# A change to a kernel

A Trainium2 kernel in raw Bass. Each change is traced through the code before it is run; then its result is given, and at the end why.

## The inputs

From the reference program:

~~~python
D_MODEL = 1024
BATCH = 1
SEQ = 512
DEPTH = 2
CHUNK = 64
Q_BLOCK = 128
PLE_DIM = 256
MIX_WIDTH = D_MODEL // 2
POOL_WINDOWS = (2, 4, 8, 16)
POOL_GROUPS = len(POOL_WINDOWS)
POOL_GROUP_DIM = MIX_WIDTH // POOL_GROUPS
CONV_WIDTH = 3
ATTN_HEADS = 4
ATTN_HEAD_DIM = MIX_WIDTH // (2 * ATTN_HEADS)
ATTN_V_DIM = 2 * ATTN_HEAD_DIM
ATTN_QK_WIDTH = ATTN_HEADS * 2 * ATTN_HEAD_DIM
ATTN_V_WIDTH = ATTN_HEADS * ATTN_V_DIM
N_BRANCHES = 3
D_IN = 4 * MIX_WIDTH + 2 * ATTN_QK_WIDTH + ATTN_V_WIDTH + N_BRANCHES * D_MODEL
D_FF = 4 * D_MODEL
EPS = 1e-6
NEG_INF = -1e30
GRID_W = 64
CTX_LEN = 256
N_EVEN = (DEPTH + 1) // 2
N_ODD = DEPTH // 2
N_MOD = 6
D_FF_2 = 4 * D_MODEL
HEAD_DIM = D_MODEL // 16
MLA_HEADS = 8
MLA_NOPE = HEAD_DIM
MLA_ROPE = HEAD_DIM // 2
MLA_V = HEAD_DIM
MLA_Q_LORA = 3 * D_MODEL // 8
MLA_KV_LORA = D_MODEL // 4
GQA_HEADS = 8
GQA_KV_HEADS = 2
GQA_DIM = HEAD_DIM
ATTN_IN = sum(ATTN_PARTS)
MIX_WIDTH_2 = MLA_HEADS * MLA_V + GQA_HEADS * GQA_DIM
def setup_inputs(seed=0):
    out = dict(first_inputs(seed))
    for name, value in second_inputs(seed + 1).items():
        if name != "x":
            out[name + "_2"] = value
    return out
def setup_inputs(seed=0):
    import zlib
    import numpy as np
    out = dict(_drawn_inputs(seed))
    spreads = {}
    factors = {'lam_q1': 4.707,
     'lam_q2': 3.337,
     'norm_ple_g': 3.513,
     'ctx_2': 7.004,
     'norm2_g_2': 8.0,
     'a_q_a_g_2': 8.0,
     'a_w_q_b_2': 5.865,
     'a_kv_a_g_2': 8.0,
     'a_q_norm_g_2': 33.458,
     'a_k_norm_g_2': 32.538,
     'h_f_freq_2': 25.332,
     'final_g_2': 2.736,
     'h_w_in_2': 3.159,
     'h_conv_w_2': 3.365,
     'h_conv_b_2': 8.0,
     'h_f_w1_2': 3.28,
     'h_f_w2_2': 3.31,
     'h_f_b2_2': 3.405,
     'h_f_w3_2': 3.234,
     'h_f_b3_2': 7.055,
     'h_f_w4_2': 3.024,
     'h_skip_2': 8.0,
     'h_w_out_2': 3.19}
    for name, (base, spread) in spreads.items():
        noise = np.random.default_rng([zlib.crc32(name.encode()), seed]).standard_normal(out[name].shape)
        drawn = base * np.exp(spread * noise) if base else spread * noise
        out[name] = jnp.asarray(drawn.astype(out[name].dtype))
    for name, factor in factors.items():
        out[name] = (out[name] * factor).astype(out[name].dtype)
    return out
~~~

## The kernel

This version passes the check below. Parts that the changes do not touch are left out, as marked.

~~~python
import math
from contextlib import ExitStack
import numpy as np
import concourse.bass as bass
from concourse import mybir
F32 = mybir.dt.float32
FR = mybir.dt.float32r
ALU = mybir.AluOpType
ACT = mybir.ActivationFunctionType
AXX = mybir.AxisListType.X
S = 512
D = 1024
NC = 256
EPS = 1e-6
RAWN = 2048
RAWS = 2
PLACES = 3
# ... lines 18 to 35 left out
    for name, l, _, k in param_layout():
# ... lines 37 to 63 left out
def tables():
# ... lines 65 to 73 left out
    M = [np.concatenate([np.full((64, S), x), table(f, 8)], 0) for f, x in ((np.cos, 1.0), (np.sin, 0.0))]
    M = [np.concatenate([m, np.zeros((32, S))], 0) for m in M]
# ... lines 76 to 84 left out
    hi, lo = math.log(1e-2) / 0.3, math.log(1e-2) / 1.5
# ... lines 86 to 100 left out
    parts = [x.reshape(4, 128, 17).transpose(1, 0, 2).reshape(128, 68) for x in (f, fh, f - fh)]
# ... lines 102 to 167 left out
    mlp(3, 1, "mlp_w1_2", "mlp_w2_2")
    return out
SHARED = {name: sem for sem, names in {
# ... lines 171 to 178 stand in the diff
        self.value, self.count, self.owner, self.bank, self.place = {}, {}, {}, {}, {}
        self.counted = False
class Lane:
# ... lines 182 to 187 left out
    def then_inc(self, sem, key, by=1):
        at = SHARED.get(sem, sem)
        if self.eng is None:
            n = self.book.count[at] = self.book.count.get(at, 0) + by
            assert (sem, key) not in self.book.value, (sem, key)
            assert at == sem or self.book.owner.setdefault(at, self.name) == self.name, (sem, key)
            self.book.value[sem, key] = n
        else:
            self.ins.then_inc(self.sems[at], by)
        self.sig = (sem, key)
        return self
    def wait_ge(self, sem, key):
        if self.eng is None:
            return
        n, at = self.book.value[sem, key], SHARED.get(sem, sem)
        if self.held.get(at, 0) < n:
            self.eng.wait_ge(self.sems[at], n)
            self.held[at] = n
    def settle(self):
        if self.sig is None:
            self.steps += 1
            self.then_inc(self.name + "_step", self.steps)
        self.wait_ge(*self.sig)
# ... lines 211 to 214 left out
    def activation(self, out, in_, func, **kw):
        return self.put(self.eng and self.eng.activation(out, in_, func, **kw))
    def tensor_tensor(self, out, a, b, op):
        return self.put(self.eng and self.eng.tensor_tensor(out, a, b, op))
    def tensor_scalar(self, out, a, s1, s2, op0, op1=None):
# ... lines 220 to 238 left out
    def take(self, lane, *freed):
        i = self.n % len(self.places)
        for e in self.free[i]:
            lane.wait_ge(*e)
        self.free[i] = freed
        self.n += 1
        return self.places[i]
def allocate(nc, ctx):
    _, NP = param_columns()
    def sb(name, shape, dt=F32):
        return ctx.enter_context(nc.sbuf_tensor(name, shape, dt))
# ... lines 250 to 255 left out
    for name in ("UH", "UL"):
# ... lines 257 to 260 left out
    FA, FB = twice("FA", "FB", [128, 14336])
    Hs, HB = twice("Hs", "HB", [128, 8, S])
    return dict(
        FA=FA, FB=FB, Hs=Hs, HB=HB, **stream,
        raw=sb("raw", [128, RAWS * RAWN]), wh=sb("wh", [128, PLACES * RAWN], FR),
        wl=sb("wl", [128, PLACES * RAWN], FR),
        RH=sb("RH", [128, 8, S], FR), RL=sb("RL", [128, 8, S], FR),
        SC=sb("SC", [128, 4, 528]), PB=sb("PB", [128, 2304]), PR=sb("PR", [128, NP]),
        CO=sb("CO", [128, sum(CWIDTH)]), ST=sb("ST", [128, 8, 8]), MOD=sb("MOD", [128, 2, 48, 2]),
        RQ=sb("RQ", [128, 36]), MC=sb("MC", [128, 32]), XS=sb("XS", [128, 32]), SH=sb("SH", [128, 8, 2], FR),
        PS=ctx.enter_context(nc.psum_tensor("PS", [128, 8 * 512], F32)))
VM, KG, GV, GQ, KM, QM, PT, TM = 0, 3072, 4608, 5376, 7424, 8960, 9984, 13056
TG = QM
# ... lines 274 to 279 stand in the diff
FILL_AT = {n: i for i, n in enumerate([n for n in range(16) if n % 4][:11])}
BLOCKS2 = [(h + x, q) for h in range(0, 16, 2) for q in range(4) for x in range(2)]
STEPS = [(0, 0), (0, 1), (1, 0), (1, 1)]
CHUNKS2 = [(s, 2, q, j) for q in range(4) for s in ("up", "dn") for j in range(4)]
# ... lines 284 to 287 left out
    return ("b_ev", (i, 1)) if BLOCKS2[i][0] >= 8 and i % 2 else ("b_ed", i)
MODS_AT = [{c: i for i, c in enumerate((3, 4, 5, 6, 7, 12, 13, 14) + tuple(range(15, 31)))}, {4 + i: i for i in range(24)}]
HIDDEN_AT = {1 + 2 * n: n for n in range(3)}
# ... lines 291 to 296 stand in the diff
    at, _ = param_columns()
    Hs, UH, UL, raw, wh, wl, RH, RL, FA, SC, PB, PR, CO, ST, MOD, MC, XS, SH, PS = (bufs[n] for n in (
        "Hs", "UH", "UL", "raw", "wh", "wl", "RH", "RL", "FA", "SC", "PB", "PR", "CO", "ST", "MOD", "MC", "XS", "SH", "PS"))
    FB, HB, RQ, UHP, ULP = bufs["FB"], bufs["HB"], bufs["RQ"], bufs["UHP"], bufs["ULP"]
    wall = aps["wall"]
    book = Book()
    index = {x[0]: i for i, x in enumerate(plan)}
    halves_of = [i for i, x in enumerate(plan) if x[4]]
    ring = [i for i in halves_of if plan[i][4] is True]
    place = {i: s for s, i in enumerate(ring)}
    def before(i):
        return place[i] if i in place else place[next(x for x in ring if x > i)]
    co, o = {}, 0
    for n, w in zip(CONSTS, CWIDTH):
# ... lines 311 to 316 left out
    def ps(key, n=512, p=128, o=0):
        b = book.bank[key] if book.counted else 0
        return PS[0:p, 512 * b + o:512 * b + o + n]
# ... lines 320 to 322 left out
    def fa(o, n, p=128):
        return FA[0:p, o:o + n]
    def fat(o, k, n=512):
        return FA[:, o + k * n:o + (k + 1) * n]
    def sc(i, a=16, b=528, p=128):
        return SC[0:p, i, a:b]
# ... lines 329 to 340 left out
    def whole(tag):
        i = index[tag]
        return raw[0:plan[i][2], (i % RAWS) * RAWN:(i % RAWS) * RAWN + plan[i][3]]
    def pair(tag, o, n=128):
        if tag == ("cs",):
            return FB[:, CS + o:CS + o + n], FB[:, CS + 2048 + o:CS + 2048 + o + n]
        if tag == ("ct",):
            return HB[:, o:o + n], HB[:, 2048 + o:2048 + o + n]
        i = index[tag]
        a = (place[i] % PLACES) * RAWN + o
        return (wh[0:plan[i][2], a:a + n], wl[0:plan[i][2], a:a + n])
# ... lines 352 to 360 left out
    def hid(M, k):
        return R(k) if M == 3 else U(k)
# ... lines 363 to 375 left out
        return fa(KM, 512) if n in (2, 5) else SSQ
# ... lines 377 to 405 left out
    X_LAST = {1: ("ao", 0, 7), 2: ("up", 0, 3, 7), 3: ("dn", 0, 3, 7), 4: ("ao", 1, 7), 5: ("up", 1, 3, 7),
              6: ("gv", 0), 7: ("gv", 1), 8: ("up", 2, 3, 7), 9: ("iv", 3, 1, 3)}
# ... lines 408 to 418 left out
    FIRST = {0: ("qk", 0, 0), 1: ("up", 0, 0, 0), 3: ("qk", 1, 0), 4: ("up", 1, 0, 0), 7: ("up", 2, 0, 0), 8: ("hw", 0), 9: ("up", 3, 0, 0)}
    def queries(h):
        x = 512 * (h % 2)
        return ULP[0:96, 2048 + x:2560 + x] if h // 2 % 2 else FA[0:96, QM + x:QM + x + 512]
# ... lines 423 to 428 stand in the diff
        return lambda k: MOD[:, M - 2, 40 + k, 0:1]
    def tensor_program(p):
        spare = list(range(8))
        freed = {b: () for b in range(8)}
        def take(key, *frees, of=range(8), held=False):
            b = next(x for x in spare if x in of)
            spare.remove(b)
            if not held:
                spare.append(b)
            for e in freed[b]:
                p.wait_ge(*e)
            freed[b] = frees
            book.bank[key] = b
            return b
        def release(*keys):
            for key in keys:
                spare.append(book.bank[key])
        def three(out, pair_w, pair_x, start, stop):
            (a, b), (x, y) = pair_w, pair_x
            p.matmul(out, a, x, start, False)
            p.matmul(out, a, y, False, False)
            return p.matmul(out, b, x, False, stop)
        def group(key, out, items):
            n = len(items)
            for i, (w, x, made) in enumerate(items):
                for e in made:
                    p.wait_ge(*e)
                three(out, w, x, i == 0, i == n - 1)
            p.then_inc("sum", key)
        def from_x(tag, keys, frees, n, of=range(8), by_tile=False):
# ... lines 459 to 519 left out
        def square_sums(n):
            take(("ms", n), ("rs", n) if n < 10 else ("ms", n))
            out = ps(("ms", n))
            if n in WHOLE:
                p.wait_ge("ssq", (n, 7))
# ... lines 525 to 528 left out
            p.wait_ge("ssq", (n, 6))
# ... lines 530 to 535 left out
        def last_sums(tiles):
# ... lines 537 to 539 left out
            if first:
                p.wait_ge("ssq", (10, 6))
# ... lines 542 to 558 left out
        def filters(c):
            if c in HIDDEN_AT:
# ... lines 561 to 567 left out
                else:
                    p.wait_ge("w23", 0)
                    p.wait_ge("hid", n - 1)
# ... lines 571 to 573 left out
            if c in SPECTRA_AT:
# ... lines 575 to 577 left out
                for f in range(2):
                    for x in range(2):
                        key = ("fs", s, f, x, par)
                        if t4 % 2 == 0:
                            take(key, ("fs_k" if par else "fs_c", (s, f, x)), held=True)
                        p.wait_ge("f_lo", (s, x, t4))
                        three(ps(key), pair(("cs",), 1024 * x + 256 * t4 + 128 * f), taps(x), t4 % 2 == 0, t4 % 2 == 1)
# ... lines 585 to 594 left out
            if c in TAPS_AT:
# ... lines 596 to 598 left out
                for d in range(2):
                    key = ("ft", s, t4, d)
                    take(key, ("f_tap", (s, t4, d)))
# ... lines 602 to 610 stand in the diff
                    if first:
                        first_x(("up", M, q, j), keys, frees, n)
                    else:
                        from_x(("up", M, q, j), keys, frees, n, by_tile=n in (7, 9) and q == 0 and j == 1)
                    if M == 2:
                        filters(8 * q + j)
                for j in range(4):
                    tag = ("dn", M, q, j)
                    p.wait_ge("w_lo", tag)
                    for m in range(2):
                        key = ("dn", M, q, 2 * j + m)
                        take(key, ("h_dn", (M, q, 2 * j + m)))
                        if (M, q, j, m) == (3, 3, 3, 1):
                            for k in range(8):
                                p.wait_ge("r_lo", (M, q, k))
                                three(ps(key), pair(tag, 256 * k + 128 * m), hid(M, k), k == 0, k == 7)
# ... lines 627 to 629 left out
                            continue
                        group(key, ps(key), [(pair(tag, 256 * k + 128 * m), hid(M, k), [("r_lo", (M, q, k))]) for k in range(8)])
                    if M == 2:
                        filters(8 * q + 4 + j)
        def layer(l):
# ... lines 635 to 682 left out
            p.wait_ge("raw%d" % (index["pw", l] % RAWS), ("pw", l))
            for i in range(4):
# ... lines 685 to 687 left out
                p.matmul(ps(key), whole(("pw", l))[:, 128 * i:128 * i + 128], fat(LM, i), True, True).then_inc("sum", key)
# ... lines 689 to 724 left out
            def fill(f, head=None):
# ... lines 726 to 747 left out
                for m in range(2):
                    key = ("bo", l, br, 2 * j + m)
                    take(key, ("bo_v", (l, br, 2 * j + m)), of=range(7))
                    part = "ya" if br == 0 else "yb"
# ... lines 752 to 815 left out
            group(key + (0,), ps(key + (0,), NC), [(pair(tag, stride * k + o), C(k), [("c_lo", k)]) for k in range(8)])
# ... lines 817 to 827 left out
        def second_attention():
# ... lines 829 to 924 left out
                        group(key, ps(key, w), [(pair(tag, 288 + 128 * k), pairf(768 * k + o, w), [("kv_lo", (i, k))]) for k in range(2)])
# ... lines 926 to 928 left out
                    group(key, ps(key, 512, 96), [(pair(tag, 96 * k, 96), pairf(1536 + 512 * k, 512), [("cq_lo", k)]) for k in range(3)])
# ... lines 930 to 954 left out
            def b_scores(*blocks):
# ... lines 956 to 967 left out
                def part(i, o, w):
                    qa, ka, _, _ = operands(i)
                    b = 1024 * (i % 2)
                    p.matmul(PS[:, b + o:b + o + w], qa, ka[:, o:o + w], True, True)
                    if o:
                        p.then_inc("sum", ("bs", i))
                    elif early_max(i):
                        p.then_inc("sum", ("bh", i))
# ... lines 976 to 1048 left out
        def hyena():
            low, high = range(4), range(4, 8)
            def chunk(j):
                tag = ("hw", j)
                keys = [tag + (m,) for m in range(2)]
# ... lines 1054 to 1080 left out
            def inverse(s, f, of=low):
                p.wait_ge("w_lo", ("ct",))
                for k in range(4):
                    key = ("ib", s, f, k)
                    take(key, ("iv_s", (s, f, k)), of=of)
                    for par in range(2):
                        for x in range(2):
                            p.wait_ge("y_lo" if par == 0 else "y_lo_g", (s, f, x))
# ... lines 1089 to 1092 left out
            def out_part(j, ks):
                p.wait_ge("w_lo", ("ho", j))
                for m in range(2):
# ... lines 1096 to 1098 left out
                    for k in ks:
                        p.wait_ge("ym_lo", k)
# ... lines 1101 to 1165 left out
    def scalar_program(a):
        done = [0]
        two = Turns([0, 1])
        def w_hi(tag, ahead=1):
            while done[0] < len(halves_of) and before(halves_of[done[0]]) <= place[index[tag]] + ahead:
                i = halves_of[done[0]]
                t = plan[i][0]
                a.wait_ge("raw%d" % (i % RAWS), t)
                if t == ("cs",):
                    a.wait_ge("sum", ("bv", 63))
                elif t == ("ct",):
                    a.wait_ge("spill", 0)
# ... lines 1178 to 1185 stand in the diff
            else:
                a.wait_ge("sum", X_LAST[n] if n != 3 or k < 4 else ("pr", 0, 7))
            if n == 7:
# ... lines 1189 to 1191 left out
            a.activation(X(n, k)[0], Hs[:, k, :], ACT.Copy, scale=gain(n, k)).then_inc("e_hi", (n, k))
        def stream(n, k):
# ... lines 1194 to 1196 left out
            if k == 0:
# ... lines 1198 to 1207 left out
                a.activation(SSQ, Hs[:, 0, :], ACT.Square).then_inc("h_sq", (n, 0))
                return
            freed = ("ssq", (n, k)) if k < 7 or n in WHOLE else ("sum", ("ms", n))
            s = book.place["sq", n, k] = two.take(a, freed)
            a.activation(sc(s), Hs[:, k, :], ACT.Square).then_inc("h_sq", (n, k))
# ... lines 1213 to 1217 left out
        def norm_hi(n, second=None, shift=None):
            for k in range(8):
# ... lines 1220 to 1226 left out
                else:
                    a.wait_ge("sum", {0: ("qk", 0, 3), 3: ("qk", 1, 3), 7: ("up", 2, 0, 1), 8: ("hw", 0, 1), 9: ("up", 3, 0, 1)}[n])
                if shift is None:
                    a.activation(X(n, k)[0], scr(("u", n, k)), ACT.Copy).then_inc("u_hi", (n, k))
# ... lines 1231 to 1244 left out
        def filters(c):
            if c in HIDDEN_AT:
# ... lines 1247 to 1252 left out
                a.activation(y, y, ACT.Sin).then_inc("hid", n)
                if n == 2:
                    a.settle()
                    a.activation(FB[:, HID:HID + 512], y, ACT.Copy).then_inc("hid_hi", 0)
            if c in SPECTRA_AT:
                s, t4 = SPECTRA_AT[c]
                if t4 == 1:
                    a.wait_ge("sum", ("fs", s, 1))
                    for f in range(2):
                        if s:
                            a.wait_ge("k_out%d" % f, s - 1)
                        for x in range(2):
                            a.activation(spectrum(f, x)[0], ps(("fs", s, f, x, 0)), ACT.Copy).then_inc("fs_c", (s, f, x))
# ... lines 1266 to 1270 left out
            if c in TAPS_AT:
                s, t4 = TAPS_AT[c]
                before = (s, t4 - 1) if t4 else (s - 1, 3)
                a.wait_ge("f_tap", (s, t4, 1))
                if before[0] < 0:
                    a.wait_ge("r_lo", (2, 0, 1))
                else:
                    a.wait_ge("f_ssq", before)
                    a.wait_ge("sum", ("fs",) + before)
                if t4 == 0 and s:
                    a.wait_ge("sum", ("fn", s - 1))
                a.activation(sc(2) if t4 else FQ, fa(QR, 512), ACT.Square)
                a.activation(sc(3), fa(QR + 512, 512), ACT.Square).then_inc("f_sq", (s, t4))
                if t4 == 0:
                    a.wait_ge("f_qr", s)
                for x in range(2):
                    a.activation(taps(x)[0], fa(QR + 512 * x, 512), ACT.Copy).then_inc("f_hi", (s, x, t4))
# ... lines 1288 to 1294 stand in the diff
                            x = scr(("relu", M, q, k))
                            a.activation(x, x, ACT.Square).then_inc("r_sq", (M, q, k))
                            a.settle()
                        else:
                            if q == 0 and j == 0:
# ... lines 1300 to 1302 left out
                                a.activation(x, x, ACT.Relu, bias=ST[:, 5, k:k + 1]).then_inc("r_relu", (M, q, k))
                            else:
                                a.wait_ge("sum", ("up", M, q, k))
                                s = book.place["relu", M, q, k] = two.take(a, ("r_lo", (M, q, k)))
                                x = sc(s)
                                a.activation(x, ps(("up", M, q, k)), ACT.Relu).then_inc("r_relu", (M, q, k))
                            a.wait_ge("r_sq", (M, q, k))
                        if q:
                            a.wait_ge("sum", ("dn", M, q - 1, 7))
                        else:
                            a.wait_ge("sum", (("wo", 0, 7), ("wo", 1, 7), ("aw", 7), ("ho", 7))[M])
                        a.activation(hid(M, k)[0], x, ACT.Copy).then_inc("r_hi", (M, q, k))
                    if M == 2:
                        filters(8 * q + j)
                    if M < 2 and q == 0 and j == 0:
                        for v in range(2 - M):
# ... lines 1319 to 1324 stand in the diff
                    if M == 2:
                        filters(8 * q + 4 + j)
        def layer(l):
# ... lines 1328 to 1331 left out
            hn = Turns([0, 1, 2, 3], ("u_lo", (n, 6)), ("u_lo_g", (n, 7)))
# ... lines 1333 to 1335 left out
            for k in range(8):
# ... lines 1337 to 1340 left out
                a.activation(sc(s), fat(LQ if k < 4 else LK, k % 4), ACT.Square).then_inc("hn_sq", (l, k))
# ... lines 1342 to 1350 left out
            for t in range(4):
                a.wait_ge("sum", ("v", l, 1, t))
                a.activation(fa(LV + 512 * t, 512), ps(("v", l, t)), ACT.Copy).then_inc("v", (l, t))
            for j in range(2):
                w_hi(("pa", l, j))
                for k in (2 * j, 2 * j + 1):
# ... lines 1357 to 1359 left out
                    a.activation(fat(LM, k), ps(("pa", l, k)), ACT.Copy).then_inc("pa_o", (l, k))
            for j in range(2):
                w_hi(("cx", l, j))
                for k in (2 * j, 2 * j + 1):
                    a.wait_ge("sum", ("cx", l, k))
                    a.activation(fat(LG, k), ps(("cx", l, k)), ACT.Copy).then_inc("cx", (l, k))
            for j in range(2):
                w_hi(("cc", l, j))
            for k in range(4):
# ... lines 1369 to 1371 left out
                a.activation(RH[:, k, :], scr(("ya", l, k)), ACT.Copy).then_inc("part_hi", ("ya", l, k))
# ... lines 1373 to 1389 left out
                    a.activation(PB[:, b:b + nk], ps(("sc", l, i, x), nk), ACT.Exp, bias=st[:, 1:2], scale=RQ[:, c:c + 1],
                                 accum_out=st[:, 2:3]).then_inc("p_exp", (l, i, x))
            def turn(i):
# ... lines 1393 to 1395 left out
                a.activation(sc(s, 16, 16 + nk), ps(("tr", l, i), nk), ACT.Copy).then_inc("p_t", (l, i))
            def out_square(h):
                a.wait_ge("o_x", (l, h))
                s = book.place["osq", l, h] = att.take(a, ("o_n", (l, h)))
                a.activation(sc(s), fat(LQ, h), ACT.Square).then_inc("o_sq", (l, h))
# ... lines 1401 to 1403 left out
            def yc_high(h):
                a.wait_ge("o_n", (l, h))
                a.wait_ge("sum", ("bo", l, 0, 7))
                a.activation(RH[:, h, :], fat(LQ, h), ACT.Copy).then_inc("yc_hi", (l, h))
# ... lines 1408 to 1645 left out
        def om_hi(i):
# ... lines 1647 to 1653 left out
        def hyena():
# ... lines 1655 to 1685 left out
            def signal(s):
                for t4 in range(4):
                    a.wait_ge("sum", ("sg", s, t4))
                    a.wait_ge("sum", ("sv", s - 1, 1, 3) if s else ("dn", 2, 3, 7))
                    a.activation(UH[:, t4, :], ps(("sg", s, t4)), ACT.Copy).then_inc("sg_hi", (s, t4))
            def skip(s):
                od, hf = STEPS[s]
                a.wait_ge("sum", ("sg", s, 3))
                for i in range(4):
                    k = 4 * hf + i
                    a.activation(fat(VV, k), fat(VV, k), ACT.Copy, scale=col("h_skip_2", 0, 8 * od + k)).then_inc("xs", (s, i))
            def butterfly(s, f):
                for x in range(2):
# ... lines 1699 to 1701 left out
                    a.activation(T[x], ps(("sv", s, f, 2 * x)), ACT.Copy).then_inc("bf_c", (s, f, x))
            def products(s, f):
                a.wait_ge("sum", ("iv", s - 1 + f, 1 - f, 3) if (s, f) != (0, 0) else ("dn", 2, 3, 7))
                for i, (e, x) in enumerate((("p_even", Z[1]), ("p_even", Z[3]), ("p_odd", Z[0]), ("p_odd", T[0]))):
                    a.wait_ge(e, (s, f, i % 2))
                    a.activation(UH[:, 4 + i, :], x, ACT.Copy).then_inc("y_hi", (s, f, i))
            def mixed(hf):
                for k in range(4 * hf, 4 * hf + 4):
                    a.wait_ge("vx", (2 + hf, k % 4))
                    a.wait_ge("sum", ("hw", 11, 1))
                    a.activation(RH[:, k, :], fat(VV, k), ACT.Copy).then_inc("ym_hi", k)
# ... lines 1713 to 1762 left out
        w_hi(("up", 2, 0, 0))
        norm_root(7)
        norm_hi(7, ("up", 2, 0, 1), lambda k: MOD[:, 0, 24 + k, 0:1])
# ... lines 1766 to 1770 left out
        w_hi(("up", 3, 0, 0))
        norm_root(9)
        norm_hi(9, ("up", 3, 0, 1), lambda k: MOD[:, 1, 24 + k, 0:1])
        mlp(3, 9)
        norm_root(10)
        for k in (6, 7):
            a.wait_ge(*h_made(10, k))
            a.activation(Hs[:, k, :], Hs[:, k, :], ACT.Copy, scale=col("final_g_2", None, k)).then_inc("fin_g", k)
        a.wait_ge("sum", ("rsb", 10, 1))
        a.activation(SSQ, ps(("rsb", 10, 1)), ACT.Copy).then_inc("fin_r", 0)
    def vector_program(v):
        done = [0]
        pairs = Turns([2, 3])
        def w_lo(tag, ahead=1):
            while done[0] < len(halves_of) and before(halves_of[done[0]]) <= place[index[tag]] + ahead:
                i = halves_of[done[0]]
# ... lines 1787 to 1794 stand in the diff
                v.tensor_scalar(ST[:, 4, 0:4], ps(("ms", n, 0), 4), 1.0 / D, EPS, MUL, ADD)
                v.settle()
                v.wait_ge("sum", ("ms", n))
# ... lines 1798 to 1810 left out
            if n in (2, 5):
                for k in range(2):
                    h, lo = proj(512 * k, 512)
                    v.wait_ge("pp_hi", (n // 3, k))
                    v.tensor_tensor(lo, fa(512 * k, 512), h.bitcast(F32), SUB).then_inc("pp_lo", (n // 3, k))
# ... lines 1816 to 1819 left out
        def projection_low(l, j):
            h, lo = proj(1024, 1024)
            v.wait_ge("pj_hi", (l, j))
            v.tensor_tensor(lo, whole(("pj", l, j)), h.bitcast(F32), SUB).then_inc("pj_lo", (l, j))
        def early_low(n, k):
            v.wait_ge("e_hi", (n, k))
            h, lo = X(n, k)
            v.stt(lo, Hs[:, k, :], gain(n, k), h.bitcast(F32), MUL, SUB).then_inc("e_lo", (n, k))
# ... lines 1828 to 1844 left out
        def norm_low(n, k, shift=None):
            h, lo = X(n, k)
            v.wait_ge("u_hi", (n, k))
            if shift is None:
                v.tensor_tensor(lo, scr(("u", n, k)), h.bitcast(F32), SUB).then_inc("u_lo", (n, k))
            else:
                v.stt(lo, scr(("u", n, k)), shift(k), h.bitcast(F32), ADD, SUB).then_inc("u_lo", (n, k))
        def norm(n):
            rstd_h(n)
            shift = None
            if n >= 6:
                _, l, sec = mod_norm(n)
# ... lines 1857 to 1885 left out
        def phase(n):
# ... lines 1887 to 1890 left out
            v.wait_ge("sum", ("hid", n))
            v.tensor_scalar(y, ps(("hid", n), 512, r), col("h_f_b%d_2" % (n + 1), 0, 0, r), col("h_f_freq_2", 0, n, r),
                            ADD, MUL).then_inc("hid_y", n)
# ... lines 1894 to 1902 left out
            if n == 2:
                v.memset(FB[64:128, HID + 512:HID + 1024].bitcast(F32), 0.0)
                v.wait_ge("hid_hi", 0)
                v.tensor_tensor(FB[0:64, HID + 512:HID + 1024], y[0:64], FB[0:64, HID:HID + 512].bitcast(F32), SUB).then_inc("hid_lo", 0)
# ... lines 1907 to 1922 left out
        def filters(c):
# ... lines 1924 to 1928 left out
            if c in SPECTRA_AT and SPECTRA_AT[c][1] == 3:
                s = SPECTRA_AT[c][0]
                v.wait_ge("sum", ("fs", s, 3))
                for f in range(2):
                    for x in range(2):
                        (ka, kb), odd = spectrum(f, x), ps(("fs", s, f, x, 1))
                        v.wait_ge("fs_c", (s, f, x))
# ... lines 1936 to 1962 left out
        def mlp(M, n):
            gate = gate_of(M)
# ... lines 1965 to 1970 stand in the diff
                            v.wait_ge("sum", ("up", M, q, k))
                            if M < 2:
                                v.wait_ge("rs", n)
                                v.stt(sc(s), ps(("up", M, q, k)), 0.0, rstd(n), MAX, MUL).then_inc("r_x", (M, q, k))
                            else:
                                v.tensor_tensor(sc(s), ps(("up", M, q, k)), rstd(n), MUL).then_inc("r_x", (M, q, k))
                        x = scr(("relu", M, q, k))
                        if M >= 2:
                            v.wait_ge("r_relu", (M, q, k))
                            y = x if q == 0 and j == 0 else ps(("up", M, q, k))
                            v.tensor_tensor(x, y, x, MUL).then_inc("r_sq", (M, q, k))
                        v.wait_ge("r_hi", (M, q, k))
                        h, lo = hid(M, k)
                        v.tensor_tensor(lo, x, h.bitcast(F32), SUB).then_inc("r_lo", (M, q, k))
# ... lines 1985 to 1993 left out
                        modulation(M, MODS_AT[M][c])
                if M == 2 and q == 3:
# ... lines 1996 to 2001 stand in the diff
                            v.wait_ge("h_dn", (M, q - 1, k))
                        add_h("h_dn", (M, q, k), ps(("dn", M, q, k)), k, gate(k) if gate else None)
# ... lines 2004 to 2012 left out
        def layer(l):
# ... lines 2014 to 2083 left out
            for j in range(2):
                w_lo(("cc", l, j))
                for k in (2 * j, 2 * j + 1):
# ... lines 2087 to 2096 left out
                    v.stt(y, sc(x), col("conv_w", l, 8 + k), y, MUL, ADD).then_inc("cv", (l, k))
# ... lines 2098 to 2270 left out
        def context_low():
            for k in range(8):
                h, lo = C(k)
                v.wait_ge("c_hi", k)
                v.stt(lo, fa(PT + NC * k, NC), MOD[:, 0, k, 1:2], h.bitcast(F32), ADD, SUB).then_inc("c_lo", k)
        def second_attention():
# ... lines 2277 to 2281 left out
            def latent(m):
# ... lines 2283 to 2291 left out
                for i in range(2):
                    h, lo = pairf(768 * i + o, w)
# ... lines 2294 to 2310 left out
            def cq_low(m):
                h, lo = pairf(1536 + 512 * m, 512)
# ... lines 2313 to 2403 left out
            def weights(i):
                st, x = ST[:, i % 4, :], PB[:, 768 * (i % 3):768 * (i % 3) + 768]
                v.wait_ge("b_exp", i)
                v.reciprocal(st[:, 3:4], st[:, 2:3])
                v.settle()
                v.tensor_scalar(x, x, st[:, 3:4], None, MUL).then_inc("b_p", i)
# ... lines 2410 to 2451 left out
        def hyena():
# ... lines 2453 to 2479 left out
            def products(s, f):
                even0, odd0, even1, odd1 = (ps(("sv", s, f, i)) for i in range(4))
                k0, k1, k2, k3 = (fat(XX, i) for i in range(4))
                before = (s - 1 + f, 1 - f)
# ... lines 2484 to 2521 left out
                    v.tensor_tensor(UL[:, t, :], Z[1 + 2 * i], UH[:, t, :].bitcast(F32), SUB).then_inc("y_lo", (s, f, i))
# ... lines 2523 to 2542 left out
                v.tensor_tensor(RL[:, k, :], fat(VV, k), RH[:, k, :].bitcast(F32), SUB).then_inc("ym_lo", k)
# ... lines 2544 to 2612 left out
    def gpsimd_program(g):
        def square_sum(n):
            for k in range(1, 8 if n in WHOLE else 7):
# ... lines 2616 to 2618 left out
                g.tensor_tensor(SSQ, SSQ, scr(("sq", n, k)), ADD).then_inc("ssq", (n, k))
        def norm_low(n):
            for k in (1, 3, 5, 7):
                g.wait_ge("u_hi", (n, k))
                g.tensor_tensor(UL[:, k, :], scr(("u", n, k)), UH[:, k, :].bitcast(F32), SUB).then_inc("u_lo_g", (n, k))
        def om_low(k):
            g.wait_ge("om_hi", k)
            g.tensor_tensor(UL[:, k, :], sc(2 + k % 2), UH[:, k, :].bitcast(F32), SUB).then_inc("om_lo_g", k)
# ... lines 2627 to 2677 left out
        def filters(s, t4):
            for x in range(2):
                h, lo = taps(x)
                g.wait_ge("f_hi", (s, x, t4))
                g.tensor_tensor(lo, fa(QR + 512 * x, 512), h.bitcast(F32), SUB).then_inc("f_lo", (s, x, t4))
# ... lines 2683 to 2686 left out
                g.settle()
            g.tensor_tensor(FQ, FQ, sc(3), ADD).then_inc("f_ssq", (s, t4))
        def products(s, f):
# ... lines 2690 to 2695 stand in the diff
                g.wait_ge("bo_v", (l, 1, k))
                g.tensor_tensor(fat(LM, k), fat(LM, k), scr(("gate", l, 1, k)), ADD).then_inc("mg", (l, k))
            square_sum(3 * l + 1)
# ... lines 2699 to 2709 left out
                filters(s, t4)
        square_sum(8)
        for s in range(4):
# ... lines 2713 to 2718 stand in the diff
            g.wait_ge("fin_g", k)
            g.tensor_tensor(Hs[:, k, :], Hs[:, k, :], SSQ, MUL).then_inc("out_g", k)
    def sync_program(s):
        where = {}
        for M in range(2):
            for c, i in MODS_AT[M].items():
                q, j = divmod(c + 1, 8)
                where[("up", M, q, j) if j < 4 else ("dn", M, q, j - 4)] = (M, i)
        def weights(r):
            tag, _, p, n, _, _ = plan[r]
            if r == 1:
                s.wait_ge("ld_x3", 0)
            if r >= RAWS:
# ... lines 2732 to 2737 stand in the diff
                "raw%d" % (r % RAWS), tag, 16)
        def modulation(l, i):
# ... lines 2740 to 2750 left out
        def filter_loads(c):
            if c == 1:
                s.wait_ge("sum", ("bt", 63, 1))
                s.dma_start(PB[0:64, 1536:1728], aps["w23"]).then_inc("w23", 0, 16)
            if c in WEIGHTS_AT:
# ... lines 2756 to 2758 left out
                else:
                    s.wait_ge("sum", ("hid", 0))
# ... lines 2761 to 2824 left out
    block = ctx.enter_context(nc.Block())
    @block.sync
    def _(eng):
        sync_program(Lane("sp", book, eng, sems))
    @block.tensor
    def _(eng):
        tensor_program(Lane("pe", book, eng, sems))
    @block.scalar
    def _(eng):
        scalar_program(Lane("act", book, eng, sems))
    @block.vector
    def _(eng):
        vector_program(Lane("dve", book, eng, sems))
    @block.gpsimd
    def _(eng):
        gpsimd_program(Lane("pool", book, eng, sems))
def kernel(**inputs):
# ... lines 2842 to 2847 left out
    def tiles(a):
        return a.reshape(-1, 128).T
# ... lines 2850 to 2882 left out
    plan = loads()
    offset, n = [], 0
    for _, _, p, w, _, _ in plan:
# ... lines 2886 to 2888 left out
    for off, (_, pieces, p, w, _, _) in zip(offset, plan):
# ... lines 2890 to 2911 left out
~~~

## The check

Each version is built for the chip and then run in the instruction-level simulator with its race detector on. The run must end, and the outputs must be finite and agree with the reference within bounds. A version can fail by a data race, a semaphore race, a deadlock, NaN or inf, wrong values, a read of memory that it has not written, or a refusal by the build. The simulator fills memory that was never written with NaN and refuses most reads of bytes that still belong to an earlier tile.

## Change 1, to the kernel above

~~~diff
--- before.py
+++ after.py
@@ -171,8 +171,11 @@
     "squares": ("hn_sq", "o_sq", "j_sq", "h_sq", "c_sq"),
     "roots": ("hn_rt", "o_rt", "j_rt", "rt"),
     "means": ("hn_ms", "o_ms", "j_ms", "ms"),
-    "highs": ("c_hi", "kv_hi", "cq_hi", "om_hi", "ym_hi", "sg_hi", "y_hi"),
-    "lows": ("c_lo", "kv_lo", "cq_lo", "ym_lo", "sg_lo", "y_lo"),
+    "highs": ("c_hi", "kv_hi", "cq_hi", "om_hi", "ym_hi", "sg_hi", "y_hi", "s_hi", "t_hi"),
+    "lows": ("c_lo", "kv_lo", "cq_lo", "ym_lo", "sg_lo", "y_lo", "s_lo", "t_lo"),
+    "sums": ("ssq", "s_sum", "t_sum"),
+    "parts": ("cv", "mix"),
+    "copies": ("fs_c", "r_11", "m1_c"),
 }.items() for name in names}
 class Book:
     def __init__(self):
@@ -274,6 +277,7 @@
 LQ, LK, LV, LM, LG = 0, 2048, 4096, 6144, 10240
 SB, JUNK, MB = 1024, 3072, 4096
 X1, CS, VV, XX = 0, 4096, 8192, 12288
+TT, SS, BB = 0, 6144, 10240
 TAPS, HID, W4S, KS, QR, W4, TAP1, FEAT = 0, 2048, 3072, 8192, 12288, 13312, 14080, 8192
 MUL, ADD, SUB, MAX = ALU.mult, ALU.add, ALU.subtract, ALU.max
 BLOCKS1 = [(h, q) for h in range(4) for q in range(4)]
@@ -291,6 +295,7 @@
 TAPS_AT = {6 + 5 * s + t4: (s, t4) for s in range(4) for t4 in range(4)}
 SPECTRA_AT = {7 + 5 * s + t4: (s, t4) for s in range(4) for t4 in range(4)}
 WEIGHTS_AT = {5 + 5 * s: s for s in range(4)}
+SPLIT = {("up", 3, 1 + i // 4, i % 4): i for i in range(12)}
 def halves_ahead(part, M, q, j):
     return 2 if (part, M, q, j) in (("up", 3, 0, 1), ("up", 2, 0, 1), ("up", 2, 0, 2), ("dn", 1, 3, 1)) else 1
 def build(nc, aps, bufs, ctx, plan, offset):
@@ -423,6 +428,26 @@
     def keys(h, p0=0, p1=96):
         x = 768 * (h % 2)
         return UHP[p0:p1, 2048 + x:2816 + x] if h // 2 % 2 else FA[p0:p1, KM + x:KM + x + 768]
+    def weight_sums(tag, i, n=512):
+        o = SS + 4096 * (SPLIT[tag] % 2) + 512 * i
+        return FB[:, o + 2048:o + 2048 + n], FB[:, o:o + n]
+    def weight_sums32(tag, i, n=512):
+        o = SS + 4096 * (SPLIT[tag] % 2) + 512 * i
+        return fa(o, n)
+    def tile_sums(i):
+        if i == 1:
+            return UH[:, 0:4, 256:512], UL[:, 0:4, 256:512]
+        o = TT + 2048 * (i - 2)
+        return tuple(FB[:, a:a + 1024].rearrange("p (k c) -> p k c", c=256) for a in (o, o + 1024))
+    def tile_sums32(i):
+        x = PB[:, 0:1024] if i == 1 else fa(TT + 2048 * (i - 2) + 1024, 1024)
+        return x.rearrange("p (k c) -> p k c", c=256)
+    def block_parts(x, tag):
+        w = x.rearrange("p (k m c) -> p k m c", m=2, c=128)
+        return w[:, :, 0, :], w[:, 4:8, 1, :]
+    def following(tag):
+        i = index[tag] + 1
+        return plan[i][0] if i < len(plan) and plan[i][0] in SPLIT else None
     def gate_of(M):
         if M < 2:
             return None
@@ -602,9 +627,51 @@
                     w = FB[:, W4S + 512 * d:W4S + 512 * d + 512]
                     p.matmul(ps(key), FB[:, HID + 128 * t4:HID + 128 * t4 + 128], w, True, False)
                     p.matmul(ps(key), FB[:, HID + 512 + 128 * t4:HID + 640 + 128 * t4], w, False, True).then_inc("sum", key)
+        def seven(tag):
+            _, _, q, j = tag
+            keys = [("s7", q, j, r) for r in range(4)]
+            for r, e in enumerate((("r_11", (q, j)), ("mix", (q, j, 0)), ("mix", (q, j, 3)), ("mix", (q, j, 4)))):
+                take(keys[r], e)
+            def block(r, left, right, start):
+                for k in range(4):
+                    three(ps(keys[r], NC), left(k), right(k), start and k == 0, k == 3)
+            def weights(m, kh):
+                return lambda k: pair(tag, 256 * (4 * kh + k) + 128 * m)
+            def sums(i):
+                return lambda k: tuple(x[:, 128 * k:128 * k + 128] for x in weight_sums(tag, i - 1))
+            def tiles(kh, th):
+                return lambda k: tuple(x[:, 4 * kh + k, NC * th:NC * th + NC] for x in (UH, UL))
+            def tsums(i):
+                return lambda k: tuple(x[:, k, :] for x in tile_sums(i))
+            p.wait_ge("w_lo", tag)
+            block(0, weights(0, 0), tiles(0, 0), True)
+            p.then_inc("sum", keys[0])
+            p.wait_ge("s_lo", (tag, 0))
+            p.wait_ge("t_lo", 2)
+            block(1, sums(2), tsums(2), True)
+            p.then_inc("sum", keys[1])
+            p.wait_ge("s_lo", (tag, 1))
+            p.wait_ge("t_lo", 3)
+            block(2, sums(3), tsums(3), True)
+            p.then_inc("sum", keys[2])
+            p.wait_ge("t_lo", 1)
+            block(3, sums(1), tsums(1), True)
+            p.then_inc("sum", keys[3])
+            p.wait_ge("mix", (q, j, 1))
+            p.wait_ge("t_lo", 4)
+            block(2, weights(1, 1), tsums(4), False)
+            p.then_inc("sum", keys[2] + (1,))
+            p.wait_ge("mix", (q, j, 2))
+            block(3, sums(4), tiles(1, 1), False)
+            p.then_inc("sum", keys[3] + (1,))
+            block(0, weights(0, 1), tiles(1, 0), False)
+            p.then_inc("sum", tag[:3] + (2 * j + 1,))
         def mlp(M, n):
             for q in range(4):
                 for j in range(4):
+                    if ("up", M, q, j) in SPLIT:
+                        seven(("up", M, q, j))
+                        continue
                     ks, first = (2 * j, 2 * j + 1), q == 0 and j == 0
                     keys = [("up", M, q, k) for k in ks]
                     frees = [[("r_x" if M < 2 or first else "r_sq", (M, q, k))] for k in ks]
@@ -1178,8 +1245,51 @@
                     a.wait_ge("u_w", (8, 7))
                 elif place[i] >= PLACES:
                     a.wait_ge(*plan[ring[place[i] - PLACES]][5])
-                a.activation(pair(t, 0, plan[i][3])[0], whole(t), ACT.Copy).then_inc("w_hi", t)
+                if t in SPLIT:
+                    for x, y in zip(block_parts(pair(t, 0, plan[i][3])[0], t), block_parts(whole(t), t)):
+                        a.activation(x, y, ACT.Copy)
+                    a.then_inc("w_hi", t)
+                else:
+                    a.activation(pair(t, 0, plan[i][3])[0], whole(t), ACT.Copy).then_inc("w_hi", t)
                 done[0] += 1
+        def sums_hi(tag):
+            if tag is None:
+                return
+            a.wait_ge("s_sum", tag)
+            for x in range(2):
+                a.activation(weight_sums(tag, 2 * x, 1024)[0], weight_sums32(tag, 2 * x, 1024), ACT.Copy).then_inc("s_hi", (tag, x))
+        def tiles_hi(i):
+            a.wait_ge("t_sum", i)
+            if i == 1:
+                a.wait_ge("sum", ("up", 3, 0, 7))
+            a.activation(tile_sums(i)[0], tile_sums32(i), ACT.Copy).then_inc("t_hi", i)
+        def first_copy(tag):
+            _, M, q, j = tag
+            a.wait_ge("sum", ("s7", q, j, 0))
+            if (q, j) > (1, 1):
+                a.wait_ge("mix", (q, j - 2, 4) if j > 1 else (q - 1, j + 2, 4))
+            else:
+                a.wait_ge("r_lo", (M, 0, 7))
+            a.activation(sc(2 + j % 2, 16, 272), ps(("s7", q, j, 0), NC), ACT.Copy).then_inc("m1_c", (q, j))
+        def combined(tag):
+            _, M, q, j = tag
+            x0, x1 = sc(0), sc(1)
+            a.wait_ge("mix", (q, j, 3))
+            a.activation(x1, x1, ACT.Relu)
+            a.settle()
+            a.activation(x1, x1, ACT.Square)
+            a.settle()
+            a.wait_ge("sum", ("dn", M, q - 1, 7))
+            a.activation(hid(M, 2 * j + 1)[0], x1, ACT.Copy).then_inc("r_hi", (M, q, 2 * j + 1))
+            a.wait_ge("mix", (q, j, 4))
+            a.activation(sc(0, 272, 528), sc(0, 272, 528), ACT.Relu)
+            a.wait_ge("sum", ("up", M, q, 2 * j + 1))
+            a.wait_ge("r_lo", (M, q, 2 * j - 2) if j else (M, q - 1, 6))
+            a.activation(sc(0, 16, 272), ps(("s7", q, j, 0), NC), ACT.Relu).then_inc("r_11", (q, j))
+            a.settle()
+            a.activation(x0, x0, ACT.Square)
+            a.settle()
+            a.activation(hid(M, 2 * j)[0], x0, ACT.Copy).then_inc("r_hi", (M, q, 2 * j))
         def early_hi(n, k):
             if n == 0:
                 a.wait_ge("ld_par", 0)
@@ -1288,7 +1398,13 @@
         def mlp(M, n):
             for q in range(4):
                 for j in range(4):
+                    if ("up", M, q, j) in SPLIT:
+                        first_copy(("up", M, q, j))
                     w_hi(("up", M, q, j), halves_ahead("up", M, q, j))
+                    sums_hi(following(("up", M, q, j)))
+                    if ("up", M, q, j) in SPLIT:
+                        combined(("up", M, q, j))
+                        continue
                     for k in (2 * j, 2 * j + 1):
                         if M < 2:
                             a.wait_ge("r_x", (M, q, k))
@@ -1319,6 +1435,9 @@
                             silu(M, v)
                 for j in range(4):
                     w_hi(("dn", M, q, j), halves_ahead("dn", M, q, j))
+                    if M == 3 and q == 0:
+                        tiles_hi((3, 2, 4, 1)[j])
+                    sums_hi(following(("dn", M, q, j)))
                     if q == 3:
                         for k in (2 * j, 2 * j + 1):
                             stream(n + 1, k)
@@ -1787,8 +1906,47 @@
                 t = plan[i][0]
                 h, lo = pair(t, 0, plan[i][3])
                 v.wait_ge("w_hi", t)
-                v.tensor_tensor(lo, whole(t), h.bitcast(F32), SUB).then_inc("w_lo", t)
+                if t in SPLIT:
+                    for x, y, z in zip(block_parts(lo, t), block_parts(whole(t), t), block_parts(h.bitcast(F32), t)):
+                        v.tensor_tensor(x, y, z, SUB)
+                    v.then_inc("w_lo", t)
+                else:
+                    v.tensor_tensor(lo, whole(t), h.bitcast(F32), SUB).then_inc("w_lo", t)
                 done[0] += 1
+        def sums_lo(tag, x):
+            if tag is None:
+                return
+            h, lo = weight_sums(tag, 2 * x, 1024)
+            v.wait_ge("s_hi", (tag, x))
+            v.tensor_tensor(lo, weight_sums32(tag, 2 * x, 1024), h.bitcast(F32), SUB).then_inc("s_lo", (tag, x))
+        def tiles_lo(i):
+            h, lo = tile_sums(i)
+            v.wait_ge("t_hi", i)
+            v.tensor_tensor(lo, tile_sums32(i), h.bitcast(F32), SUB).then_inc("t_lo", i)
+        def combined(tag):
+            _, M, q, j = tag
+            u2, u3 = sc(2 + j % 2, 16, 272), sc(2 + j % 2, 272, 528)
+            m6, m7, m5 = (ps(("s7", q, j, r), NC) for r in range(1, 4))
+            v.wait_ge("sum", ("s7", q, j, 1))
+            v.wait_ge("m1_c", (q, j))
+            v.tensor_tensor(u2, u2, m6, ADD).then_inc("mix", (q, j, 0))
+            v.wait_ge("sum", ("s7", q, j, 2))
+            v.settle()
+            v.tensor_tensor(u3, u2, m7, ADD).then_inc("mix", (q, j, 1))
+            sums_lo(following(tag), 0)
+            v.wait_ge("sum", ("s7", q, j, 3))
+            v.wait_ge("mix", (q, j, 1))
+            v.tensor_tensor(sc(1, 272, 528), u3, m5, ADD).then_inc("mix", (q, j, 2))
+            sums_lo(following(tag), 1)
+            v.wait_ge("sum", ("s7", q, j, 2, 1))
+            v.tensor_tensor(sc(1, 16, 272), u2, m7, ADD).then_inc("mix", (q, j, 3))
+            v.wait_ge("sum", ("s7", q, j, 3, 1))
+            v.tensor_tensor(sc(0, 272, 528), u2, m5, ADD).then_inc("mix", (q, j, 4))
+            hidden_low(M, q, 2 * j + 1, sc(1))
+        def hidden_low(M, q, k, x):
+            v.wait_ge("r_hi", (M, q, k))
+            h, lo = hid(M, k)
+            v.tensor_tensor(lo, x, h.bitcast(F32), SUB).then_inc("r_lo", (M, q, k))
         def rstd_h(n):
             if n == 10:
                 v.wait_ge("sum", ("ms", n, 0))
@@ -1965,6 +2123,11 @@
             for q in range(4):
                 for j in range(4):
                     w_lo(("up", M, q, j), halves_ahead("up", M, q, j))
+                    if ("up", M, q, j) in SPLIT:
+                        if j:
+                            hidden_low(M, q, 2 * j - 2, sc(0))
+                        combined(("up", M, q, j))
+                        continue
                     for k in (2 * j, 2 * j + 1):
                         if M < 2 or (q == 0 and j == 0):
                             s = book.place["relu", M, q, k] = pairs.take(v, ("r_lo", (M, q, k)))
@@ -1996,6 +2159,12 @@
                     gains(8)
                 for j in range(4):
                     w_lo(("dn", M, q, j), halves_ahead("dn", M, q, j))
+                    if j == 0 and ("up", M, q, 3) in SPLIT:
+                        hidden_low(M, q, 6, sc(0))
+                    if M == 3 and q == 0:
+                        tiles_lo((3, 2, 4, 1)[j])
+                    for x in range(2):
+                        sums_lo(following(("dn", M, q, j)), x)
                     for k in (2 * j, 2 * j + 1):
                         v.wait_ge("sum", ("dn", M, q, k))
                         if q:
@@ -2690,6 +2859,34 @@
             for x in range(2):
                 g.wait_ge("z_m", (s, f, x))
                 g.tensor_tensor(Z[2 * x], Z[2 * x], Z[2 * x + 1], SUB).then_inc("z_r", (s, f, x))
+        def tile_parts():
+            def part(kh, th):
+                return fa(BB + 2048 * kh, 2048).rearrange("p (k c) -> p k c", c=512)[:, :, NC * th:NC * th + NC]
+            g.wait_ge("u_lo", (9, 7))
+            for k in range(8):
+                g.tensor_tensor(fa(BB + 512 * k, 512), UH[:, k, :].bitcast(F32), UL[:, k, :].bitcast(F32), ADD)
+            g.settle()
+            g.tensor_tensor(tile_sums32(3), part(1, 1), part(0, 1), SUB).then_inc("t_sum", 3)
+            g.settle()
+            g.tensor_tensor(tile_sums32(2), tile_sums32(3), part(0, 0), ADD).then_inc("t_sum", 2)
+            g.settle()
+            g.tensor_tensor(tile_sums32(4), part(1, 0), tile_sums32(2), SUB).then_inc("t_sum", 4)
+            g.tensor_tensor(tile_sums32(1), part(0, 1), part(0, 0), SUB).then_inc("t_sum", 1)
+            g.settle()
+        def block_sums(tag):
+            w = whole(tag).rearrange("p (k m c) -> p k m c", m=2, c=128)
+            a11, a12, a21, a22 = (w[:, 4 * kh:4 * kh + 4, m, :] for m in range(2) for kh in range(2))
+            s1, s2, s3, s4 = (weight_sums32(tag, i).rearrange("p (k c) -> p k c", c=128) for i in range(4))
+            i = SPLIT[tag]
+            if i >= 2:
+                g.wait_ge("sum", ("up", 3, 1 + (i - 2) // 4, 2 * ((i - 2) % 4) + 1))
+            g.wait_ge("raw%d" % (index[tag] % RAWS), tag)
+            g.tensor_tensor(s1, a21, a22, ADD)
+            g.tensor_tensor(s3, a11, a21, SUB)
+            g.settle()
+            g.tensor_tensor(s2, s1, a11, SUB)
+            g.settle()
+            g.tensor_tensor(s4, a12, s2, SUB).then_inc("s_sum", tag)
         def layer(l):
             norm_low(3 * l)
             for k in range(8):
@@ -2713,6 +2910,9 @@
             for f in range(2):
                 products(s, f)
         square_sum(9)
+        tile_parts()
+        for tag in SPLIT:
+            block_sums(tag)
         square_sum(10)
         g.wait_ge("fin_r", 0)
         for k in (6, 7):
@@ -2732,6 +2932,8 @@
                 before = plan[r - RAWS]
                 if before[4]:
                     s.wait_ge("w_lo", before[0])
+                    if before[0] in SPLIT:
+                        s.wait_ge("s_sum", before[0])
                 else:
                     s.wait_ge(*before[5])
             s.dma_start(whole(tag), wall[offset[r]:offset[r] + p * n].rearrange("(p n) -> p n", p=p)).then_inc(
~~~

### Trace

1. The diff, hunk by hunk.
- SHARED: `s_hi`, `t_hi` join "highs"; `s_lo`, `t_lo` join "lows"; new "sums" (`ssq`, `s_sum`, `t_sum`), "parts" (`cv`, `mix`), "copies" (`fs_c`, `r_11`, `m1_c`).
- FA offsets `TT, SS, BB = 0, 6144, 10240`; `SPLIT` numbers the up tags of M=3, q=1..3, as 0..11.
- Helpers over FA/FB, UH/UL columns 256:512, PB[0:1024].
- PE `seven`: four banks, seven products. The PE `mlp` calls it.
- ACT: partial `w_hi`, `sums_hi`, `tiles_hi`, `first_copy`, `combined`, and their calls.
- DVE: partial `w_lo`, `sums_lo`, `tiles_lo`, `combined`, `hidden_low`, and their calls.
- Pool: `tile_parts`, `block_sums`, placed between `square_sum(9)` and `square_sum(10)`.
- Sync: the raw refill also waits on `s_sum`.

2. Semaphore owners. "highs" and "copies" are incremented by ACT only, "lows" and "parts" by DVE only, "sums" by Pool only, so the owner assert in `then_inc` holds. A single compute engine increments each counter, and values are counted in its program order.

3. Algebra. With a11=(m0,kh0), a12=(m0,kh1), a21=(m1,kh0), a22=(m1,kh1): s1=a21+a22, s2=s1−a11, s3=a11−a21, s4=a12−s2. Tiles: T1=b12−b11, T3=b22−b12, T2=T3+b11, and `tile_sums32(4)`=b21−T2.
- Bank 0 = a11·b11 + a12·b21 = c11.
- u2 = m1 + s2·T2; u3 = u2 + s3·T3; `sc(1, 272, 528)` = u3 + s1·T1 = c22.
- Bank 2 then adds a22·(b21−T2); u2 plus that is c21. Bank 3 adds s4·b22; u2 plus that is c12.
This is Winograd's form and is right. `block_parts` keeps a11, a12, a22, exactly what `weights(0,0)`, `(0,1)`, `(1,1)` read.

4. Layout in FA. T2 hi/lo 0–1024/1024–2048, T3 2048–4096, T4 4096–6144; each fp32 source lies on its lo half and is replaced in place. Slot 0: fp32/lo 6144–8192, hi 8192–10240. Slot 1: 10240–12288, 12288–14336, ending at the tensor's 14336. `BB` scratch 10240–14336 overlaps slot 1, but Pool ends `tile_parts` with `g.settle()`, and ACT's slot write waits on `s_sum`, counted later. FA and FB come from `twice`, whose body is left out.

5. PSUM reuse. Does a reopened group lose its written-bits? Four separate `take` calls give four banks, so no `start` lands in another group's bank. The second blocks into banks 2 and 3 wait `("mix", (q, j, 1))` and `("mix", (q, j, 2))`, the DVE reads. The last block rewrites bank 0 after ACT's `first_copy` read: PE has waited mix 2, and DVE waited `m1_c` before mix 0, which orders it. The Trainium skill, "PSUM — Partial Sum Buffer", allows a synchronised read in mid-group. PE waits only `("s_lo", (tag, 0))` before `sums(2)` (offset 512, first 1024) and `(tag, 1)` before `sums(3)`; both halves are covered before `sums(1)`, `sums(4)`.

6. Deadlock around raw slots (RAWS=2). Take (q=1, j=0), ring place p. ACT `first_copy` waits `("sum", ("s7",1,0,0))`, which needs `w_lo` of p, issued on DVE at dn(3,0,3) with ahead 1. ACT then does `w_hi` of p+1, whose load waits only on the `w_lo` of p−1. `sums_hi` of p+1 needs Pool's `block_sums`, i=1, only a raw wait. For j=1, the load of p+2 waits `w_lo` and `s_sum` of p, both done; `block_sums` i=2 waits `("sum", ("up",3,1,1))`, the end of `seven` j=0. DVE's `sums_lo(following(tag), 0)` sits after mix 1, and PE's end of the same `seven` needs mix 2, so `s_hi` of j+1 must not need it: it needs the end of j−1 only. At j=3 `following` is a dn tag, None. Tag (3,2,0), i=4, waits up(3,1,5), long past. `square_sum(10)` is fed from q=3's dn loop, after all `block_sums`. No cycle appears.

7. T1 overwriting UH/UL. `tiles_hi(1)` waits `("sum", ("up", 3, 0, 7))`, the last PE reader of b12, and `t_sum` 1 is counted after the Pool reads of UH and UL. `tiles_lo(1)` follows through `t_hi`. `seven` never reads `tiles(0, 1)`. That closes.

8. `tile_parts` reading UL. Its sole wait is `("u_lo", (9, 7))`, a DVE event; its existence as a key shows DVE's `norm_low` does tile 7 for n=9, and Pool's `norm_low` is called only from `layer`. DVE's loop over k is left out. Pool's writes into FA and PB follow the norm of n=9; the earlier users there are hyena code, partly left out.

9. SC reuse across j. ACT `combined(j)` writes `sc(0, 16, 272)` after `("r_lo", (M, q, 2j−2))`. DVE writes `sc(0, 272, 528)` at mix 4 after its own `hidden_low(M, q, 2j−2, sc(0))` read, with `v.settle()` in `combined` between them, waiting on a later "parts" value of the same FIFO engine. DVE's `sc(1)` writes follow its previous `hidden_low` likewise, and that waited `r_hi`. At (1,0), the q=0 users of sc(0), sc(1) ended with `r_lo` (3,0,7) on DVE. `first_copy` waits `mix` (q, j−2, 4), the last u2 reader of that slot; (1,0) and (1,1) wait `r_lo` (3,0,7).

10. Same-engine hazards on ACT in `combined`. The Trainium skill, "VectorE: DVE Perf Modes", warns that a same-engine read-after-write needs a semaphore. Relu x1, settle, Square, settle, Copy: covered. Then Relu on `sc(0, 272, 528)` without a signal, Relu on `sc(0, 16, 272)` signalling `r_11`, and `a.settle()` waits on that later instruction; ACT's queue is strict FIFO, so Square reads both halves written. On DVE, u2 is settled before u3, and u3 is waited through mix 1. On Pool, s1 is settled before s2, s2 before s4; T1 reads only settled scratch. In `block_sums`, s3 precedes the settle, so `s_sum` covers all four.

11. Slot rewrite by Pool. `block_sums` i writes slot i%2 after the end of `seven` i−2; DVE's lo writes and ACT's reads of that slot precede it through `s_lo`. The hid writes wait `("sum", ("dn", M, q−1, 7))` once, ahead of both copies. `r_lo` (q, 6) is issued at dn j=0 after `w_lo` with ahead 1; that `w_lo` needs `w_hi` of dn j=1, whose place wait is the event in `plan[...][5]` of up j=2, left out; `seven` emits `("sum", ("up",3,q,2j+1))`, the likely key.

12. Operands. Pool touches SBUF only; each DVE add takes one PSUM input; all start at partition 0. Lo halves are written as float32r through FB over bytes earlier written as fp32 through FA; every PE operand is last written through FB, UH or UL.

13. Weighing. No fault is shown by the printed lines. The riskiest new access is PE's rewrite of bank 0 after ACT's `first_copy`, closed transitively by `v.wait_ge("m1_c", (q, j))` and `p.wait_ge("mix", (q, j, 2))`. Next come Pool's first writes to FA and PB, resting on the single `u_lo` wait. The version should pass.

Verdict before the run: it passes the check (chance of passing: 66 in 100).

### Result

The version failed with a data race.

~~~text
RaceCondition: Single-core race (core 0)
WRITE(FB) without proper synchronization with prior op READ(FA) which is Pool instruction #482, but this WRITE is only synchronized with Pool instructions through #481.
Prior Instruction I-27016 :  PL TensorTensor wait:S[s_sums]>=69 out=[dt.float32@FA_set+1024:[[14336, 128], [1, 1024]]] in=[dt.float32@FA_set+3072:[[14336, 128], [1, 1024]], dt.float32@FA_set+10240:[[14336, 128], [512, 4], [1, 256]]] op=AluOpType.add  update:S[s_sums]++1
Current Instruction I-25549 : DVE TensorTensor wait:S[s_highs]>=80 out=[dt.float32r@FB_set+3072:[[14336, 128], [1, 1024]]] in=[dt.float32@FA_set+3072:[[14336, 128], [1, 1024]], dt.float32@FB_set+2048:[[14336, 128], [1, 1024]]] op=AluOpType.subtract  update:S[s_lows]++1
~~~

## Trying a fix

The DVE write at FB+3072, 1024 columns, is `tiles_lo(3)`. Those bytes are `tile_sums32(3)`: `TT + 2048 * (3 - 2) + 1024`. The Pool read of FA+3072, #482, writes FA+1024, so it is the T2 sum, which reads T3 after #481 made it. `tiles_hi(3)` waits only `("t_sum", 3)`, which #481 counts, and `tiles_lo(3)` only `t_hi` 3. The change's order `(3, 2, 4, 1)` thus lets the low half overwrite T3 before Pool has used it. The same slip stands for tile 2: Pool's T4 reads `tile_sums32(2)` after `t_sum` 2. A repair must order each in-place write after the last Pool reader: `t_sum` 2 for tile 3, `t_sum` 4 for tile 2. Tiles 4 and 1 have no later reader. The wait belongs in `tiles_lo`, the sole overwriter.

~~~diff
--- before.py
+++ after.py
@@ -1923,4 +1923,5 @@
             h, lo = tile_sums(i)
             v.wait_ge("t_hi", i)
+            v.wait_ge("t_sum", {3: 2, 2: 4}.get(i, i))
             v.tensor_tensor(lo, tile_sums32(i), h.bitcast(F32), SUB).then_inc("t_lo", i)
         def combined(tag):
~~~

The low halves of tiles 3 and 2 now follow the Pool instructions that read their fp32 sources. No cycle arises: after `("u_lo", (9, 7))`, `tile_parts` waits only on its own instructions, and DVE produced that event before its dn loop. `block_sums` signals after its last read, so it lacks this slip. No memory or semaphore is added. The remaining risk is a second race that this one hid, chiefly in left-out users of PB, FA or SC. Chance of passing: 79 in 100.

The patched version passed the check.

The pass bears out the added waits for tiles 3 and 2 together; neither was run alone, and the patched version was not run on a chip. The patch cures the fault. For tiles 4 and 1 the wait adds no order beyond `t_hi`. DVE gives up starting a low half while Pool still reads its source. "DVE produced that event before its dn loop" is likely, but rests on left-out lines. The printed lines show no other low half that overwrites a source still to be read.

## Why change 1 failed

The rule is that engines are ordered only through semaphores, from the Trainium skill, "Trainium Architecture — The Big Picture". A signal that a source is ready orders nothing that the producer reads afterwards. Before the change neither the in-place split nor Pool's chained sums existed, so nothing needed this order.

A chip is open to the same fault. If DVE writes first, T2 or T4 is built from a residual. Whether that timing occurs is not run.

The trace in hindsight. What step 4 says is true, but it stopped short. It noted that "each fp32 source lies on its lo half and is replaced in place", then tested only the `BB` scratch against slot 1. It did not ask whether a source still has a reader once its own `t_sum` fires.

Step 3 had already written T2=T3+b11 and T4=b21−T2, which shows that Pool reads both sources again. All of these lines are printed.

Step 7 checked only i=1. Step 10 checked Pool against Pool and never DVE's write against Pool's reads. For the weight slots the same hazard is closed by what step 10 says last, that `s_sum` covers all four sums; step 11 checked only Pool's later rewrite of those slots. No step did this for the tiles. Step 13's "No fault is shown by the printed lines" is false. Step 12's "every PE operand" is too wide, since `seven` reads the direct weight blocks from `wh` and `wl`; that has no part in the fault.

To carry over. When a hi/lo split writes its low part over the fp32 source, list every later reader of that source, including the producer's next instructions in a chain of sums. Check that the overwriting engine's waits reach the last reader and not only the signal that the source is ready.
